# A change to a kernel

A Trainium2 kernel in raw Bass. Each change is traced through the code before it is run; then its result is given, and at the end why.

## The inputs

From the reference program:

~~~python
D_MODEL = 2048
BATCH = 1
SEQ = 512
DEPTH = 1
N_MIXERS = 4
N_HEADS = 16
HEAD_DIM = D_MODEL // N_HEADS
MLA_HEADS = 16
MLA_Q_LORA = 512
MLA_KV_LORA = 512
MLA_NOPE = 128
MLA_ROPE = 64
MLA_V = 128
ROPE_THETA = 10000.0
HGRN_EXPAND = 128
HGRN_HEADS = D_MODEL // HGRN_EXPAND
HGRN_KDIM = HGRN_EXPAND
HGRN_VDIM = D_MODEL // HGRN_HEADS
HGRN_CHUNK = 64
Q_BLOCK = 128
MOBA_BLOCK = 256
MOBA_TOPK = 3
MOBA_Q_CHUNK = 16
D_FF = 4 * D_MODEL
ALPHA = float((2 * DEPTH) ** 0.25)
BETA = float((8 * DEPTH) ** -0.25)
LN_EPS = 1e-5
RMS_EPS = 1e-6
N_MLA_LAYERS = len(range(0, DEPTH, N_MIXERS))
N_HGRN_LAYERS = len(range(1, DEPTH, N_MIXERS))
N_SB_LAYERS = len(range(2, DEPTH, N_MIXERS))
N_MOBA_LAYERS = len(range(3, DEPTH, N_MIXERS))
kernel_name = "hybrid_mla_hgrn2_stickbreak_moba_deepnorm"
F32 = jnp.float32
_drawn_inputs = setup_inputs
def setup_inputs(seed: int = 0) -> dict:
    key = jax.random.key(seed)
    ks = jax.random.split(key, 20)
    def dense(k, shape, fan_in, scale=1.0):
        return jax.random.normal(k, shape, F32) * (scale * fan_in ** -0.5)
    def gain(k, shape):
        return 1.0 + 0.05 * jax.random.normal(k, shape, F32)
    D = D_MODEL
    mla_in_w = MLA_Q_LORA + MLA_KV_LORA + MLA_ROPE
    return {
        "x": jax.random.normal(ks[0], (BATCH, SEQ, D), F32),
        "mla_w_in": dense(ks[1], (N_MLA_LAYERS, D, mla_in_w), D),
        "mla_q_norm": gain(ks[2], (N_MLA_LAYERS, MLA_Q_LORA)),
        "mla_kv_norm": gain(ks[3], (N_MLA_LAYERS, MLA_KV_LORA)),
        "mla_w_uq": dense(ks[4], (N_MLA_LAYERS, MLA_Q_LORA, MLA_HEADS * (MLA_NOPE + MLA_ROPE)), MLA_Q_LORA),
        "mla_w_ukv": dense(ks[5], (N_MLA_LAYERS, MLA_KV_LORA, MLA_HEADS * (MLA_NOPE + MLA_V)), MLA_KV_LORA),
        "mla_w_o": dense(ks[6], (N_MLA_LAYERS, MLA_HEADS * MLA_V, D), MLA_HEADS * MLA_V, BETA),
        "hgrn_w_in": dense(ks[7], (N_HGRN_LAYERS, D, 4 * D), D),
        "hgrn_lb_logits": 0.1 * jax.random.normal(ks[8], (DEPTH, D), F32),
        "hgrn_o_norm": gain(ks[9], (N_HGRN_LAYERS, D)),
        "hgrn_w_o": dense(ks[10], (N_HGRN_LAYERS, D, D), D, BETA),
        "sb_w_in": dense(ks[11], (N_SB_LAYERS, D, 3 * D), D),
        "sb_w_o": dense(ks[12], (N_SB_LAYERS, D, D), D, BETA),
        "moba_w_in": dense(ks[13], (N_MOBA_LAYERS, D, 3 * D), D),
        "moba_w_o": dense(ks[14], (N_MOBA_LAYERS, D, D), D, BETA),
        "ln_g": gain(ks[15], (DEPTH, 2, D)),
        "ln_b": 0.02 * jax.random.normal(ks[16], (DEPTH, 2, D), F32),
        "mlp_w1": dense(ks[17], (DEPTH, D, D_FF), D),
        "mlp_w2": dense(ks[18], (DEPTH, D_FF, D), D_FF, BETA),
    }
def setup_inputs(seed=0):
    import zlib
    import numpy as np
    out = dict(_drawn_inputs(seed))
    spreads = {}
    factors = {'mla_q_norm': 8.0, 'mla_kv_norm': 8.0}
    for name, (base, spread) in spreads.items():
        noise = np.random.default_rng([zlib.crc32(name.encode()), seed]).standard_normal(out[name].shape)
        drawn = base * np.exp(spread * noise) if base else spread * noise
        out[name] = __import__('jax').numpy.asarray(drawn.astype(out[name].dtype))
    for name, factor in factors.items():
        out[name] = (out[name] * factor).astype(out[name].dtype)
    return out
~~~

## The kernel

This version passes the check below. Parts that the changes do not touch are left out, as marked.

~~~python
import concourse.bass as bass
from concourse import mybir
from contextlib import ExitStack
P = 128
D = 2048
S = 512
KD = D // P
TT = S // P
LORA = 512
KL = LORA // P
HEADS = 16
PAIRS = HEADS // 2
NOPE, ROPE, VDIM = 128, 64, 128
FF = 4 * D
CHUNK = 8
CHUNKS = FF // P // CHUNK
CG = D // 512
ALPHA = 2.0 ** 0.25
SCALE = (NOPE + ROPE) ** -0.5
LN_EPS, RMS_EPS = 1e-5, 1e-6
MASKED = -1e30
HB = 1024
IN_TILES = 2 * KL + 1
IN_HB = 2 * IN_TILES
QKV_HB = 4
HB_QKV = IN_HB
HB_O = HB_QKV + QKV_HB * PAIRS
O_HB = CG * KD // 2
HB_MLP = HB_O + O_HB
UP_HB = 2 * CHUNK
DOWN_HB = CG * CHUNK // 2
MLP_HB = UP_HB + DOWN_HB
N_HB = HB_MLP + CHUNKS * MLP_HB
SLOTS = 4
RAWS = 2
SCORE_AT = {0: 0, 2: 128, 3: 512, 1: 1024}
PROB_T_AT = {0: 0, 1: 512, 3: 896, 2: 1024}
SCORE_COLS = 1280
def mla_mlp_program(nc, xT, x, w, const, gain, ln, out):
    f32, f32r = mybir.dt.float32, mybir.dt.float32r
    ALU, ACT, AX = mybir.AluOpType, mybir.ActivationFunctionType, mybir.AxisListType
    with ExitStack() as ctx:
        arena = ctx.enter_context(nc.sbuf_tensor("arena", [P, 53200], f32))
        base = nc.sbuf_base - 53200 * 4
        place = [base]
        def sb(name, shape, dt=f32, at=None):
            size = 4
            for n in shape[1:]:
                size *= n
            if at is None:
                at = place[0]
                place[0] += size
            assert at + size <= base + 53200 * 4, name
            return nc.alloc_sbuf_tensor_at(name, shape, dt, offset=at)
        def sem(name):
            return ctx.enter_context(nc.semaphore(name))
        act_hi, act_lo = sb("act_hi", [P, KD, S], f32r), sb("act_lo", [P, KD, S], f32r)
        mid_hi, mid_lo = sb("mid_hi", [P, 8, S], f32r), sb("mid_lo", [P, 8, S], f32r)
        raw = sb("raw", [P, RAWS, HB])
        w_hi, w_lo = sb("w_hi", [P, SLOTS, HB], f32r), sb("w_lo", [P, SLOTS, HB], f32r)
        table = sb("table", [P, 2 * P + 2 * S])
        ident = table[:, 0:P]
# ... lines 63 to 79 left out
        probs = sb("probs", [P, 2, SCORE_COLS])
        pt_hi = sb("pt_hi", [P, 2, SCORE_COLS], f32r)
        pt_lo = sb("pt_lo", [P, 2, SCORE_COLS], f32r)
        load_area = place[0]
        k_hi, k_lo = sb("k_hi", [P, 2, S], f32r), sb("k_lo", [P, 2, S], f32r)
        qr_hi, qr_lo = sb("qr_hi", [P, S], f32r), sb("qr_lo", [P, S], f32r)
        kr_hi, kr_lo = sb("kr_hi", [P, 2, S], f32r), sb("kr_lo", [P, 2, S], f32r)
        v_hi, v_lo = sb("v_hi", [P, TT, 2 * VDIM], f32r), sb("v_lo", [P, TT, 2 * VDIM], f32r)
        rot, swap = sb("rot", [P, S]), sb("swap", [P, S])
        q_hi, q_lo = act_hi[:, HEADS - 2:HEADS, :], act_lo[:, HEADS - 2:HEADS, :]
        x_raw = sb("x_raw", [P, KD, S], at=load_area)
        latent = sb("latent", [P, 2 * KL, S], at=overlay)
        square = sb("square", [P, KL, S], at=overlay + 4 * 2 * KL * S)
        diag = sb("diag", [P, TT, P], at=overlay + 4 * 3 * KL * S)
        rows = sb("rows", [P, TT, D], at=overlay)
        ln_rows = sb("ln_rows", [P, 4, D], at=overlay + 4 * TT * D)
        bank = ctx.enter_context(nc.psum_tensor("bank", [P, 8, 512], f32))
        def score_bank(h):
            return bank[:, 3 * h:3 * h + 3, :].rearrange("p b n -> p (b n)")
        x_loaded = [sem(f"x_loaded{i}") for i in range(KD // 2)]
        table_loaded, gains_loaded = sem("table_loaded"), sem("gains_loaded")
        rows_loaded = [sem(f"rows_loaded{t}") for t in range(TT)]
        ln_loaded = [sem(f"ln_loaded{i}") for i in range(4)]
        stored = [sem(f"stored{t}") for t in range(TT)]
        raw_loaded = [sem(f"raw_loaded{i}") for i in range(RAWS)]
        w_begun, w_hi_made, w_split, w_used = sem("w_begun"), sem("w_hi_made"), sem("w_split"), sem("w_used")
        x_hi_made, x_split = sem("x_hi_made"), sem("x_split")
        consts_made = sem("consts_made")
        in_done, latent_kept, squared = sem("in_done"), sem("latent_kept"), sem("squared")
        ssq_done, var_made, root_made, dve_chain = sem("ssq_done"), sem("var_made"), sem("root_made"), sem("dve_chain")
        diag_made, inv_spread = sem("diag_made"), sem("inv_spread")
        latent_scaled, latent_hi, latent_split = sem("latent_scaled"), sem("latent_hi"), sem("latent_split")
        rope_done, rope_swapped, rope_cosined = sem("rope_done"), sem("rope_swapped"), sem("rope_cosined")
        rope_sined, rope_rotated, rope_hi, rope_split = sem("rope_sined"), sem("rope_rotated"), sem("rope_hi"), sem("rope_split")
        zeroed = sem("zeroed")
        proj_done, proj_hi, proj_split = sem("proj_done"), sem("proj_hi"), sem("proj_split")
        scored, maxed, max_negated = sem("scored"), sem("maxed"), sem("max_negated")
        exped, sum_inverted, normed = sem("exped"), sem("sum_inverted"), sem("normed")
        transposed, pt_hi_made, pt_split = sem("transposed"), sem("pt_hi_made"), sem("pt_split")
        pv_done, o_hi_made, o_split = sem("pv_done"), sem("o_hi_made"), sem("o_split")
        block_done, rows_added, row_stats = sem("block_done"), sem("rows_added"), sem("row_stats")
        row_scaled, t_done, t_affine, t_hi, t_split = sem("row_scaled"), sem("t_done"), sem("t_affine"), sem("t_hi"), sem("t_split")
        residual_scaled, residual_made = sem("residual_scaled"), sem("residual_made")
        up_done, relu_made, hid_hi, hid_squared, hid_split = sem("up_done"), sem("relu_made"), sem("hid_hi"), sem("hid_squared"), sem("hid_split")
        out_gained, out_made = sem("out_gained"), sem("out_made")
        block = ctx.enter_context(nc.Block())
        @block.sync
        def _(sp):
            for n in range(RAWS):
                sp.dma_start(raw[:, n, :], w[n]).then_inc(raw_loaded[n], 16)
            with sp.Fori(1, N_HB // RAWS) as i:
                for s in range(RAWS):
                    sp.wait_ge(w_split, RAWS * i + s - RAWS + 1)
                    sp.dma_start(raw[:, s, :], w[bass.ds(RAWS * i + s, 1)].rearrange("o p n -> (o p) n"))\
                      .then_inc(raw_loaded[s], 16)
            for t in range(TT):
                sp.wait_ge(out_made, t + 1)
                sp.dma_start(out[t], rows[:, t, :]).then_inc(stored[t], 16)
            for t in range(TT):
                sp.wait_ge(stored[t], 16)
        @block.gpsimd
        def _(pool):
            def split(turn, s, ring_full):
                pool.wait_ge(raw_loaded[s % RAWS], 16 * (SLOTS // RAWS * turn + s // RAWS + 1))
                if ring_full:
                    pool.wait_ge(w_used, SLOTS * turn + s - SLOTS + 1)
                pool.sem_inc(w_begun, 1)
                pool.tensor_copy(w_hi[:, s, :], raw[:, s % RAWS, :]).then_inc(w_hi_made, 1)
                pool.wait_ge(w_hi_made, SLOTS * turn + s + 1)
                pool.tensor_tensor(w_lo[:, s, :], raw[:, s % RAWS, :], w_hi[:, s, :].bitcast(f32), ALU.subtract)\
                    .then_inc(w_split, 1)
            for s in range(SLOTS):
                split(0, s, False)
            with pool.Fori(1, N_HB // SLOTS) as turn:
                for s in range(SLOTS):
                    split(turn, s, True)
            for s in range(N_HB % SLOTS):
                split(N_HB // SLOTS, s, True)
        @block.scalar
        def _(act):
            for i in range(KD // 2):
                act.dma_start(x_raw[:, 2 * i:2 * i + 2, :], xT[:, 2 * i:2 * i + 2, :]).then_inc(x_loaded[i], 16)
            act.dma_start(table[:, :], const).then_inc(table_loaded, 16)
            act.dma_start(gains[:, :], gain).then_inc(gains_loaded, 16)
            for k in range(KD):
                act.wait_ge(x_loaded[k // 2], 16)
                act.activation(act_hi[:, k, :], x_raw[:, k, :], ACT.Copy).then_inc(x_hi_made, 1)
            act.wait_ge(table_loaded, 16)
            act.activation(ident_r[:, :], ident, ACT.Copy)
            act.activation(mask_r[:, :], mask, ACT.Copy).then_inc(consts_made, 1)
            def keep_latent(j):
                act.wait_ge(in_done, j + 1)
                if j == KL:
                    act.wait_ge(ssq_done, 1)
                act.activation(latent[:, j, :], bank[:, j % 2, :], ACT.Copy)
                act.activation(square[:, j % KL, :], bank[:, j % 2, :], ACT.Square).then_inc(latent_kept, 1)
            def root_of(n):
                act.wait_ge(var_made, n + 1)
                act.activation(root, ssq, ACT.Sqrt).then_inc(root_made, 1)
            def latent_his(g):
                for j in range(KL * g, KL * g + KL):
                    act.wait_ge(latent_scaled, j + 1)
                    act.activation(mid_hi[:, j, :], latent[:, j, :], ACT.Copy).then_inc(latent_hi, 1)
            def rope_swap(r):
                act.wait_ge(rope_done, r + 1)
                if r is not KEY:
                    act.wait_ge(rope_rotated, r)
                for q in range(4):
                    last = act.activation(swap[32 * q:32 * q + 32, :],
                                          bank[32 * (q ^ 1):32 * (q ^ 1) + 32, 0 if r is KEY else 6, :], ACT.Copy)
                last.then_inc(rope_swapped, 1)
            KEY = 0
            for j in range(KL):
                keep_latent(j)
            for j in range(KL, 6):
                keep_latent(j)
            root_of(0)
            latent_his(0)
            keep_latent(6)
            keep_latent(7)
            root_of(1)
            rope_swap(KEY)
            act.wait_ge(rope_rotated, 1)
            act.wait_ge(zeroed, 1)
            for h in range(2):
                half = slice(64 * h, 64 * h + 64)
                last = act.activation(kr_hi[half, h, :], rot[half, :], ACT.Copy)
            last.then_inc(rope_hi, 1)
            def proj_copy(pair, m, dst, b):
                act.wait_ge(proj_done, 6 * pair + m + 1)
                act.activation(dst, bank[:, b, :], ACT.Copy).then_inc(proj_hi, 1)
            def queries(pair):
                for h in range(2):
                    proj_copy(pair, h, q_hi[:, h, :], 6 + h)
                rope_swap(pair + 1)
            def rope_query_hi(pair):
                act.wait_ge(rope_rotated, pair + 2)
                act.activation(qr_hi[:, :], rot[:, :], ACT.Copy).then_inc(rope_hi, 1)
            def key(pair, h):
                proj_copy(pair, 2 + h, k_hi[:, h, :], 7 - h)
            def values(pair):
                for i in range(2):
                    proj_copy(pair, 4 + i, v_hi[:, 2 * i:2 * i + 2, :], 7 - i)
            def exps(pair, h):
                act.wait_ge(max_negated, 2 * pair + h + 1)
                for t in range(TT):
                    at, n = SCORE_AT[t], P * (t + 1)
                    last = act.activation(probs[:, h, at:at + n], score_bank(h)[:, at:at + n], ACT.Exp,
                                          bias=neg_max[:, h, t:t + 1], scale=SCALE, accum_out=row_sum[:, h, t:t + 1])
                last.then_inc(exped, 1)
            def prob_t_his(pair, h):
                act.wait_ge(transposed, 2 * pair + h + 1)
                for a, b in ((0, 512), (512, SCORE_COLS)):
                    act.activation(pt_hi[:, h, a:b], score_bank(h)[:, a:b], ACT.Copy).then_inc(pt_hi_made, 1)
            def head_out_hi(pair, h):
                act.wait_ge(pv_done, 2 * pair + h + 1)
                act.activation(act_hi[:, bass.ds(2 * pair + h, 1), :].rearrange("p o s -> p (o s)"), bank[:, 3 * h, :],
                               ACT.Copy).then_inc(o_hi_made, 1)
            def attention(pair, ahead):
                exps(pair, 0)
                exps(pair, 1)
                if ahead:
                    queries(pair + 1)
                prob_t_his(pair, 0)
                if ahead:
                    key(pair + 1, 0)
                    rope_query_hi(pair + 1)
                prob_t_his(pair, 1)
                if ahead:
                    key(pair + 1, 1)
                head_out_hi(pair, 0)
                head_out_hi(pair, 1)
                if ahead:
                    values(pair + 1)
            queries(0)
            rope_query_hi(0)
            latent_his(1)
            key(0, 0)
            key(0, 1)
            values(0)
            with act.Fori(0, PAIRS - 1) as pair:
                attention(pair, True)
            attention(PAIRS - 1, False)
            act.wait_ge(o_split, HEADS)
            for t in range(TT):
                act.dma_start(rows[:, t, :], x[t]).then_inc(rows_loaded[t], 16)
            for i in range(4):
                act.dma_start(ln_rows[:, i, :], ln[i].partition_broadcast(P)).then_inc(ln_loaded[i], 16)
            root_of(2)
            for k in range(KD):
                act.wait_ge(t_done, k + 1)
                if k >= 2:
                    act.wait_ge(t_split, k - 1)
                act.activation(two[:, k % 2, :], bank[:, 4 + k % 2, :], ACT.Identity,
                               scale=gains[:, 8 + k:9 + k], bias=gains[:, 8 + KD + k:9 + KD + k]).then_inc(t_affine, 1)
            def hidden(c, j):
                act.wait_ge(up_done, CHUNK * c + j + 1)
                b = j % 2
                if isinstance(c, int) and c == 0 and j < 2:
                    act.wait_ge(t_split, KD)
                else:
                    act.wait_ge(hid_squared, CHUNK * c + j - 1)
                act.activation(two[:, b, :], bank[:, 6 + b, :], ACT.Relu).then_inc(relu_made, 1)
                act.wait_ge(relu_made, CHUNK * c + j + 1)
                act.activation(mid_hi[:, j, :], two[:, b, :], ACT.Square).then_inc(hid_hi, 1)
            for j in range(CHUNK):
                hidden(0, j)
            with act.Fori(1, CHUNKS) as c:
                for j in range(CHUNK):
                    hidden(c, j)
            root_of(3)
            for t in range(TT):
                act.wait_ge(row_scaled, 2)
                act.activation(rows[:, t, :], rows[:, t, :], ACT.Identity, scale=rstd[:, t:t + 1],
                               bias=nmr[:, t:t + 1]).then_inc(out_gained, 1)
        @block.vector
        def _(dve):
            links = [0]
            def link(instruction):
                instruction.then_inc(dve_chain, 1)
                links[0] += 1
                dve.wait_ge(dve_chain, links[0])
            def inv_root(n, src, scale, eps):
                dve.tensor_scalar(ssq, src, scale, eps, ALU.mult, ALU.add).then_inc(var_made, 1)
                dve.wait_ge(root_made, n + 1)
                link(dve.reciprocal(inv, root))
                link(dve.tensor_tensor(tmp, inv, inv, ALU.mult))
                link(dve.tensor_tensor(tmp, tmp, ssq, ALU.mult))
                link(dve.tensor_scalar(tmp, tmp, -0.5, 1.5, ALU.mult, ALU.add))
                link(dve.tensor_tensor(rstd, inv, tmp, ALU.mult))
            dve.memset(ones[:, :], 1.0).then_inc(consts_made, 1)
            for k in range(KD):
                dve.wait_ge(x_hi_made, k + 1)
                dve.tensor_tensor(act_lo[:, k, :], x_raw[:, k, :], act_hi[:, k, :].bitcast(f32), ALU.subtract)\
                   .then_inc(x_split, 1)
            dve.wait_ge(x_split, KD)
# ... lines 316 to 319 left out
            def scale_latent(g):
                dve.wait_ge(ssq_done, g + 1)
                if g:
                    dve.wait_ge(inv_spread, g)
                inv_root(g, bank[:, 2, TT * g:TT * g + TT], 1.0 / LORA, RMS_EPS)
                for t in range(TT):
                    last = dve.tensor_scalar(diag[:, t, :], ident, rstd[:, t:t + 1], None, ALU.mult)
                last.then_inc(diag_made, 1)
                dve.wait_ge(inv_spread, g + 1)
                for j in range(KL * g, KL * g + KL):
                    dve.scalar_tensor_tensor(out=latent[:, j, :], in0=latent[:, j, :], scalar=gains[:, j:j + 1],
                                             in1=bank[:, 3, :], op0=ALU.mult, op1=ALU.mult).then_inc(latent_scaled, 1)
            def latent_los(g):
                for j in range(KL * g, KL * g + KL):
                    dve.wait_ge(latent_hi, j + 1)
                    dve.tensor_tensor(mid_lo[:, j, :], latent[:, j, :], mid_hi[:, j, :].bitcast(f32), ALU.subtract)\
                       .then_inc(latent_split, 1)
            KEY = 0
            def rotate(r, b):
                dve.wait_ge(rope_swapped, r + 1)
                if r is not KEY:
                    dve.wait_ge(rope_split, r)
                dve.tensor_tensor(rot[:, :], bank[:, b, :], rope_cos, ALU.mult).then_inc(rope_cosined, 1)
                dve.tensor_tensor(swap[:, :], swap[:, :], rope_sin, ALU.mult).then_inc(rope_sined, 1)
                dve.wait_ge(rope_cosined, r + 1)
                dve.wait_ge(rope_sined, r + 1)
                dve.tensor_tensor(rot[:, :], rot[:, :], swap[:, :], ALU.add).then_inc(rope_rotated, 1)
            dve.wait_ge(gains_loaded, 16)
            scale_latent(0)
            latent_los(0)
            scale_latent(1)
            rotate(KEY, 0)
            dve.wait_ge(rope_hi, 1)
            for h in range(2):
                half = slice(64 * h, 64 * h + 64)
                last = dve.tensor_tensor(kr_lo[half, h, :], rot[half, :], kr_hi[half, h, :].bitcast(f32), ALU.subtract)
            last.then_inc(rope_split, 1)
            def proj_rest(pair, m, lo, hi, b):
                dve.wait_ge(proj_hi, 6 * pair + m + 1)
                dve.tensor_tensor(lo, bank[:, b, :], hi.bitcast(f32), ALU.subtract).then_inc(proj_split, 1)
            def queries(pair):
                for h in range(2):
                    proj_rest(pair, h, q_lo[:, h, :], q_hi[:, h, :], 6 + h)
                rotate(pair + 1, 6)
            def rope_query_lo(pair):
                dve.wait_ge(rope_hi, pair + 2)
                dve.tensor_tensor(qr_lo[:, :], rot[:, :], qr_hi[:, :].bitcast(f32), ALU.subtract).then_inc(rope_split, 1)
            def key(pair, h):
                proj_rest(pair, 2 + h, k_lo[:, h, :], k_hi[:, h, :], 7 - h)
            def values(pair):
                for i in range(2):
                    part = slice(2 * i, 2 * i + 2)
                    proj_rest(pair, 4 + i, v_lo[:, part, :].rearrange("p t d -> p (t d)"),
                              v_hi[:, part, :].rearrange("p t d -> p (t d)"), 7 - i)
            def maxima(pair, h):
                dve.wait_ge(scored, 2 * pair + h + 1)
                for t in range(TT):
                    at, n = SCORE_AT[t], P * (t + 1)
                    last = dve.reduce_max(row_max[:, h, t:t + 1], score_bank(h)[:, at:at + n], AX.X)
                last.then_inc(maxed, 1)
                dve.wait_ge(maxed, 2 * pair + h + 1)
                dve.tensor_scalar(neg_max[:, h, :], row_max[:, h, :], -SCALE, None, ALU.mult).then_inc(max_negated, 1)
            def normalise(pair, h):
                dve.wait_ge(exped, 2 * pair + h + 1)
                dve.reciprocal(inv_sum[:, h, :], row_sum[:, h, :]).then_inc(sum_inverted, 1)
                dve.wait_ge(sum_inverted, 2 * pair + h + 1)
                for t in range(TT):
                    at, n = SCORE_AT[t], P * (t + 1)
                    last = dve.tensor_scalar(probs[:, h, at:at + n], probs[:, h, at:at + n], inv_sum[:, h, t:t + 1],
                                             None, ALU.mult)
                last.then_inc(normed, 1)
            def prob_t_los(pair, h):
                for i, (a, b) in enumerate(((0, 512), (512, SCORE_COLS))):
                    dve.wait_ge(pt_hi_made, 4 * pair + 2 * h + i + 1)
                    dve.tensor_tensor(pt_lo[:, h, a:b], score_bank(h)[:, a:b], pt_hi[:, h, a:b].bitcast(f32),
                                      ALU.subtract).then_inc(pt_split, 1)
            def head_out_lo(pair, h):
                dve.wait_ge(o_hi_made, 2 * pair + h + 1)
                head = bass.ds(2 * pair + h, 1)
                dve.tensor_tensor(act_lo[:, head, :].rearrange("p o s -> p (o s)"), bank[:, 3 * h, :],
                                  act_hi[:, head, :].rearrange("p o s -> p (o s)").bitcast(f32), ALU.subtract)\
                   .then_inc(o_split, 1)
            def attention(pair, ahead):
                maxima(pair, 0)
                maxima(pair, 1)
                normalise(pair, 0)
                normalise(pair, 1)
                if ahead:
                    queries(pair + 1)
                prob_t_los(pair, 0)
                if ahead:
                    key(pair + 1, 0)
                    rope_query_lo(pair + 1)
                prob_t_los(pair, 1)
                if ahead:
                    key(pair + 1, 1)
                head_out_lo(pair, 0)
                head_out_lo(pair, 1)
                if ahead:
                    values(pair + 1)
            queries(0)
            rope_query_lo(0)
            latent_los(1)
            key(0, 0)
            key(0, 1)
            values(0)
            with dve.Fori(0, PAIRS - 1) as pair:
                attention(pair, True)
            attention(PAIRS - 1, False)
            def row_bank(cg, t):
                return bank[:, t + (4 if cg % 2 == 0 else 0), :]
            def add_rows(rnd, cg):
                for t in range(TT):
                    dve.wait_ge(block_done, 16 * rnd + 4 * cg + t + 1)
                    part = rows[:, t, 512 * cg:512 * cg + 512]
                    scale = ALPHA if isinstance(rnd, int) and rnd == 0 else 1.0
                    dve.scalar_tensor_tensor(out=part, in0=part, scalar=scale, in1=row_bank(cg, t), op0=ALU.mult,
                                             op1=ALU.add).then_inc(rows_added, 1)
            def measure(rnd, cg):
                for t in range(TT):
                    dve.wait_ge(rows_added, 16 * rnd + 4 * cg + t + 1)
                    last = dve.bn_stats(stats[:, t, cg, :], rows[:, t, 512 * cg:512 * cg + 512])
                last.then_inc(row_stats, 1)
            def aggregate(n):
                dve.wait_ge(row_stats, 4 * n + 4)
                for t in range(TT):
                    last = dve.bn_aggr(moments[:, t, :], stats[:, t, :, :].rearrange("p c s -> p (c s)"))
                link(last)
                inv_root(2 + n, moments[:, :, 1], 1.0, LN_EPS)
                link(dve.tensor_tensor(tmp, moments[:, :, 0], rstd, ALU.mult))
                dve.tensor_scalar(nmr, tmp, -1.0, None, ALU.mult).then_inc(row_scaled, 1)
# ... lines 451 to 462 left out
            for k in range(KD):
# ... lines 464 to 466 left out
                dve.tensor_tensor(act_lo[:, k, :], two[:, k % 2, :], act_hi[:, k, :].bitcast(f32), ALU.subtract)\
                   .then_inc(t_split, 1)
            def hidden(c, j):
                b = bank[:, 6 + j % 2, :]
                dve.wait_ge(relu_made, CHUNK * c + j + 1)
                dve.scalar_tensor_tensor(out=b, in0=b, scalar=0.0, in1=two[:, j % 2, :], op0=ALU.max, op1=ALU.mult)\
                   .then_inc(hid_squared, 1)
                dve.wait_ge(hid_squared, CHUNK * c + j + 1)
                dve.wait_ge(hid_hi, CHUNK * c + j + 1)
                dve.tensor_tensor(mid_lo[:, j, :], b, mid_hi[:, j, :].bitcast(f32), ALU.subtract).then_inc(hid_split, 1)
            def residual(i):
                t, half = i // 2, slice(1024 * (i % 2), 1024 * (i % 2) + 1024)
                part = rows[:, t, half]
                dve.scalar_tensor_tensor(out=part, in0=part, scalar=ALPHA, in1=ln_rows[:, 0, half], op0=ALU.mult,
                                         op1=ALU.mult).then_inc(residual_scaled, 1)
                dve.wait_ge(residual_scaled, i + 1)
                dve.scalar_tensor_tensor(out=part, in0=ln_rows[:, 1, half], scalar=ALPHA, in1=part, op0=ALU.mult,
                                         op1=ALU.add).then_inc(residual_made, 1)
            dve.wait_ge(ln_loaded[0], 16)
            dve.wait_ge(ln_loaded[1], 16)
            dve.wait_ge(t_done, KD)
            for j in range(CHUNK):
                hidden(0, j)
                residual(j)
            dve.wait_ge(residual_made, 8)
            for cg in range(CG):
                add_rows(1, cg)
            with dve.Fori(1, CHUNKS - 1) as c:
                for j in range(CHUNK):
                    hidden(c, j)
                for cg in range(CG):
                    add_rows(c + 1, cg)
            for j in range(CHUNK):
                hidden(CHUNKS - 1, j)
            for cg in range(CG):
                add_rows(CHUNKS, cg)
                measure(CHUNKS, cg)
            aggregate(1)
            dve.wait_ge(ln_loaded[2], 16)
# ... lines 506 to 511 left out
        def _(pe):
            read_out = [0]
            def weights_read():
                read_out[0] += 1
            def product(out_, a_hi, a_lo, b_hi, b_lo, start, stop):
                first_pass = pe.matmul(out_, a_hi, b_hi, start=start, stop=False)
                if read_out[0]:
                    first_pass.then_inc(w_used, read_out[0])
                    read_out[0] = 0
                pe.matmul(out_, a_hi, b_lo, start=False, stop=False)
                return pe.matmul(out_, a_lo, b_hi, start=False, stop=stop)
            def stream_tile(n, slot, dst, ready=None):
                for half in range(2):
                    s = (slot + half) % SLOTS
                    pe.wait_ge(w_split, n + half + 1)
                    for kk in range(KD // 2):
                        k = half * KD // 2 + kk
                        if ready:
                            ready(k)
                        cols = slice(P * kk, P * kk + P)
                        last = product(dst, w_hi[:, s, cols], w_lo[:, s, cols], act_hi[:, k, :], act_lo[:, k, :],
                                       k == 0, k == KD - 1)
                    weights_read()
                return last
            def in_tile(j, b):
                if not (isinstance(j, int) and j < 2):
                    pe.wait_ge(latent_kept, j - 1)
                last = stream_tile(2 * j, 2 * b, bank[:, b, :])
                return last
            def sum_squares(g):
                pe.wait_ge(latent_kept, KL * g + KL)
                for t in range(TT):
                    for j in range(KL):
                        last = pe.matmul(bank[:, 2, TT * g + t:TT * g + t + 1], square[:, j, P * t:P * t + P], ones[:, 0:1],
                                         start=j == 0, stop=j == KL - 1)
                last.then_inc(ssq_done, 1)
            def spread_inverse(g):
                pe.wait_ge(diag_made, g + 1)
                if g:
                    pe.wait_ge(latent_scaled, KL)
                for t in range(TT):
                    last = pe.matmul(bank[:, 3, P * t:P * t + P], ones[:, :], diag[:, t, :], start=True, stop=True)
                last.then_inc(inv_spread, 1)
            for j in range(2):
                def x_ready(k, j=j):
                    if j == 0:
                        pe.wait_ge(x_split, k + 1)
                last = stream_tile(2 * j, 2 * j, bank[:, j, :], x_ready)
                last.then_inc(in_done, 1)
            with pe.Fori(1, 3) as i:
                for b in range(2):
                    in_tile(2 * i + b, b).then_inc(in_done, 1)
            pe.wait_ge(consts_made, 2)
            sum_squares(0)
            in_tile(6, 0).then_inc(in_done, 1)
            spread_inverse(0)
            in_tile(7, 1).then_inc(in_done, 1)
            pe.wait_ge(latent_kept, 7)
            def squares_midway(k):
                if k == 10:
                    sum_squares(1)
            stream_tile(16, 0, bank[:, 0, :], squares_midway).then_inc(rope_done, 1)
            def head_tile(pair, hb, at, lat, dst, width=P):
                s = (HB_QKV + hb) % SLOTS
                pe.wait_ge(w_split, HB_QKV + QKV_HB * pair + hb + 1)
                for k in range(KL):
                    cols = slice(at + width * k, at + width * k + P)
                    last = product(dst, w_hi[:, s, cols], w_lo[:, s, cols], mid_hi[:, lat + k, :], mid_lo[:, lat + k, :],
                                   k == 0, k == KL - 1)
                return last
            def first(pair):
                return isinstance(pair, int) and pair == 0
            def query(pair, h):
                if first(pair):
                    pe.wait_ge(latent_split, KL)
                else:
                    pe.wait_ge(proj_split, 6 * pair - h)
                last = head_tile(pair, 0, KL * P * h, 0, bank[:, 6 + h, :])
                last.then_inc(proj_done, 1)
                if h:
                    weights_read()
            def rope_query(pair):
                pe.wait_ge(proj_split, 6 * pair + 1)
                head_tile(pair, 1, 0, 0, bank[:, 6, :]).then_inc(rope_done, 1)
                weights_read()
            def key(pair, h):
                if h == 0:
                    if first(pair):
                        pe.wait_ge(latent_split, 2 * KL)
                    pe.wait_ge(proj_split, 6 * pair + 2)
                else:
                    pe.wait_ge(rope_rotated, pair + 2)
                head_tile(pair, 2, KL * P * h, KL, bank[:, 7 - h, :]).then_inc(proj_done, 1)
                if h:
                    weights_read()
            def value(pair, i):
                s = (HB_QKV + 3) % SLOTS
                pe.wait_ge(w_split, HB_QKV + QKV_HB * pair + 4)
                pe.wait_ge(proj_split, 6 * pair + 3 + i)
                for half in range(2):
                    tok = slice(P * (2 * i + half), P * (2 * i + half) + P)
                    for k in range(KL):
                        cols = slice(2 * VDIM * k, 2 * VDIM * k + 2 * VDIM)
                        last = product(bank[:, 7 - i, 256 * half:256 * half + 256], mid_hi[:, KL + k, tok],
                                       mid_lo[:, KL + k, tok], w_hi[:, s, cols], w_lo[:, s, cols], k == 0, k == KL - 1)
                last.then_inc(proj_done, 1)
                if i:
                    weights_read()
            def scores(pair, h):
# ... lines 621 to 625 left out
                for t in range(TT):
                    q, keys = slice(P * t, P * t + P), slice(0, P * (t + 1))
                    dst = score_bank(h)[:, SCORE_AT[t]:SCORE_AT[t] + P * (t + 1)]
                    product(dst, q_hi[:, h, q], q_lo[:, h, q], k_hi[:, h, keys], k_lo[:, h, keys], True, False)
                    product(dst, qr_hi[:, q], qr_lo[:, q], kr_hi[:, h, keys], kr_lo[:, h, keys], False, False)
                    last = pe.matmul(dst[:, P * t:P * t + P], ident_r[:, :], mask_r[:, :], start=False, stop=True)
                last.then_inc(scored, 1)
            def transpose_probs(pair, h):
                pe.wait_ge(normed, 2 * pair + h + 1)
                for k in range(TT):
                    for t in range(k, TT):
                        at = PROB_T_AT[k] + P * (t - k)
                        last = pe.transpose(score_bank(h)[:, at:at + P],
                                            probs[:, h, SCORE_AT[t] + P * k:SCORE_AT[t] + P * k + P], ident)
                last.then_inc(transposed, 1)
            def weigh_values(pair, h):
                if h == 0:
                    pe.wait_ge(proj_split, 6 * pair + 6)
                pe.wait_ge(pt_split, 4 * pair + 2 * h + 2)
                for k in range(TT):
                    at, n = PROB_T_AT[k], S - P * k
                    v = slice(VDIM * h, VDIM * h + VDIM)
                    last = product(bank[:, 3 * h, P * k:S], v_hi[:, k, v], v_lo[:, k, v], pt_hi[:, h, at:at + n],
                                   pt_lo[:, h, at:at + n], k == 0, k == TT - 1)
                last.then_inc(pv_done, 1)
            def attention(pair, ahead):
                scores(pair, 0)
                scores(pair, 1)
                if ahead:
                    query(pair + 1, 0)
                    query(pair + 1, 1)
                    rope_query(pair + 1)
                transpose_probs(pair, 0)
                if ahead:
                    key(pair + 1, 0)
                transpose_probs(pair, 1)
                if ahead:
                    key(pair + 1, 1)
                    value(pair + 1, 0)
                weigh_values(pair, 0)
                weigh_values(pair, 1)
                if ahead:
                    value(pair + 1, 1)
            query(0, 0)
            query(0, 1)
            spread_inverse(1)
            rope_query(0)
            key(0, 0)
            key(0, 1)
            value(0, 0)
            value(0, 1)
            attention(0, True)
            with pe.Fori(1, PAIRS - 1) as pair:
                attention(pair, True)
            attention(PAIRS - 1, False)
            def row_block(rnd, cg, parity, m, n, src_hi, src_lo, last_m):
                s = (HB_O + m) % SLOTS
                pe.wait_ge(w_split, n + 1)
                for t in range(TT):
                    dst = bank[:, t + (0 if parity else 4), :]
                    if m == 0 and not (isinstance(rnd, int) and rnd == 0 and cg < 2):
                        if parity == 0 and isinstance(cg, int) and cg == 0:
                            if t >= 2:
                                pe.wait_ge(hid_split, CHUNK * (rnd - 1) + 5 + t)
                        else:
                            pe.wait_ge(rows_added, 16 * rnd + 4 * cg - 8 + t + 1)
                    for kk in range(2):
                        k = 2 * m + kk
                        tok = slice(P * t, P * t + P)
                        cols = slice(512 * kk, 512 * kk + 512)
                        last = product(dst, src_hi[:, k, tok], src_lo[:, k, tok], w_hi[:, s, cols], w_lo[:, s, cols],
                                       k == 0, m == last_m and kk == 1)
                    if m == last_m:
                        last.then_inc(block_done, 1)
                weights_read()
            for cg in range(CG):
                for m in range(KD // 2):
                    if cg == 0 and m == KD // 2 - 1:
                        pe.wait_ge(o_split, HEADS)
                    row_block(0, cg, cg % 2, m, HB_O + KD // 2 * cg + m, act_hi, act_lo, KD // 2 - 1)
            def transpose_rows(k):
                if k % 4 == 0:
                    pe.wait_ge(normed, HEADS + k // 4 + 1)
                if k >= 2:
                    pe.wait_ge(t_split, k - 1)
                for t in range(TT):
                    last = pe.transpose(bank[:, 4 + k % 2, P * t:P * t + P], rows[:, t, P * k:P * k + P], ident)
                last.then_inc(t_done, 1)
            def up_tile(c, j, b, ready=None):
                if isinstance(j, int) and j < 2:
                    pe.wait_ge(rows_added, 16 * c + 12)
                else:
                    pe.wait_ge(hid_split, CHUNK * c + j - 1)
                n = HB_MLP + MLP_HB * c + 2 * j
                stream_tile(n, (HB_MLP + 2 * b) % SLOTS, bank[:, 6 + b, :], ready).then_inc(up_done, 1)
            def down(c):
                n = HB_MLP + MLP_HB * c + UP_HB
                for cg in range(CG):
                    for m in range(CHUNK // 2):
                        if cg == 0:
                            pe.wait_ge(hid_split, CHUNK * c + 2 * m + 2)
                        row_block(c + 1, cg, cg % 2, m, n + CHUNK // 2 * cg + m, mid_hi, mid_lo, CHUNK // 2 - 1)
            def first_ready(k):
                if k == 0:
                    transpose_rows(0)
                    transpose_rows(1)
                if k + 2 < KD:
                    transpose_rows(k + 2)
                pe.wait_ge(t_split, k + 1)
            up_tile(0, 0, 0, first_ready)
            up_tile(0, 1, 1)
            with pe.Fori(1, CHUNK // 2) as i:
                for b in range(2):
                    up_tile(0, 2 * i + b, b)
            down(0)
            with pe.Fori(1, CHUNKS) as c:
                for b in range(2):
                    up_tile(c, b, b)
                with pe.Fori(1, CHUNK // 2) as i:
                    for b in range(2):
                        up_tile(c, 2 * i + b, b)
                down(c)
def _stream(w_in, w_uq, w_ukv, w_o, w1, w2):
    import numpy as np
    out = np.zeros((N_HB, P, HB), np.float32)
    w_in = np.concatenate([w_in[:, :2 * LORA], w_in[:, 2 * LORA:], w_in[:, 2 * LORA:]], axis=1)
    out[:IN_HB] = w_in.reshape(2, KD // 2, P, IN_TILES, P).transpose(3, 0, 2, 1, 4).reshape(IN_HB, P, HB)
    qkv = out[HB_QKV:HB_O].reshape(PAIRS, QKV_HB, P, HB)
    uq = w_uq.reshape(KL, P, PAIRS, 2, NOPE + ROPE)
    qkv[:, 0] = uq[..., :NOPE].transpose(2, 1, 3, 0, 4).reshape(PAIRS, P, HB)
# ... lines 756 to 758 left out
    qkv[:, 3] = ukv[..., NOPE:].transpose(2, 1, 0, 3, 4).reshape(PAIRS, P, HB)
    out[HB_O:HB_MLP] = w_o.reshape(KD // 2, 2, P, CG, 512).transpose(3, 0, 2, 1, 4).reshape(O_HB, P, HB)
    mlp = out[HB_MLP:].reshape(CHUNKS, MLP_HB, P, HB)
    mlp[:, :UP_HB] = w1.reshape(2, KD // 2, P, CHUNKS, CHUNK, P).transpose(3, 4, 0, 2, 1, 5)\
        .reshape(CHUNKS, UP_HB, P, HB)
    mlp[:, UP_HB:] = w2.reshape(CHUNKS, CHUNK // 2, 2, P, CG, 512).transpose(0, 4, 1, 3, 2, 5)\
        .reshape(CHUNKS, DOWN_HB, P, HB)
    return out
def _tables():
    import numpy as np
    inv = (1.0 / (np.float32(10000.0) ** (np.arange(0, ROPE, 2, dtype=np.float32) / np.float32(ROPE)))).astype(np.float32)
    ang = inv[:, None] * np.arange(S, dtype=np.float32)[None, :]
    cos, sin = np.cos(ang).astype(np.float32), np.sin(ang).astype(np.float32)
    ident = np.eye(P, dtype=np.float32)
    mask = np.where(np.arange(P)[None, :] <= np.arange(P)[:, None], 0.0, MASKED).astype(np.float32)
    return np.ascontiguousarray(np.concatenate(
        [ident, mask, np.concatenate([cos] * 4), np.concatenate([-sin, sin] * 2)], axis=1))
def kernel(x, mla_w_in, mla_q_norm, mla_kv_norm, mla_w_uq, mla_w_ukv, mla_w_o,
           hgrn_w_in, hgrn_lb_logits, hgrn_o_norm, hgrn_w_o, sb_w_in, sb_w_o, moba_w_in, moba_w_o,
           ln_g, ln_b, mlp_w1, mlp_w2):
    import numpy as np
    import concourse.bacc as _bacc
    from concourse.bass_utils import run_bass_kernel_spmd as _run
    x = np.asarray(x)[0]
    arrays = {
# ... lines 784 to 790 left out
    }
    nc = _bacc.Bacc("TRN2", target_bir_lowering=False, num_devices=1)
    args = [nc.dram_tensor(name, a.shape, mybir.dt.float32, kind="ExternalInput").ap() for name, a in arrays.items()]
    out = nc.dram_tensor("out_rows", (TT, P, D), mybir.dt.float32, kind="ExternalOutput").ap()
# ... lines 795 to 798 left out
~~~

## The check

Each version is built for the chip and then run in the instruction-level simulator with its race detector on. The run must end, and the outputs must be finite and agree with the reference within bounds. A version can fail by a data race, a semaphore race, a deadlock, NaN or inf, wrong values, a read of memory that it has not written, or a refusal by the build. The simulator fills memory that was never written with NaN and refuses most reads of bytes that still belong to an earlier tile. The race detector takes semaphore waits and drains, with what follows from them, as order. Queue order serves between TensorE's matmuls and transposes, except in the row-tile case below; on another engine it does not order a compute instruction's write after an earlier compute instruction's read, whatever the distance. It also counts as data races, when nothing orders them, two engines on one PSUM bank and 32-partition quadrant, reads included; two matmuls from different row tiles of one tiling mode into one bank and quadrant; and two Pool instructions in which different Q7 cores both read or both write the same 16 partitions, the cores being counted from each operand's start partition. A wait on an engine's compute instruction covers its earlier compute instructions. Most reads of SBUF or PSUM bytes last written under another tensor's name are refused, padding included.

## Change 1, to the kernel above

~~~diff
--- before.py
+++ after.py
@@ -102,7 +102,7 @@
         ln_loaded = [sem(f"ln_loaded{i}") for i in range(4)]
         stored = [sem(f"stored{t}") for t in range(TT)]
         raw_loaded = [sem(f"raw_loaded{i}") for i in range(RAWS)]
-        w_begun, w_hi_made, w_split, w_used = sem("w_begun"), sem("w_hi_made"), sem("w_split"), sem("w_used")
+        w_hi_made, w_split, w_used = sem("w_hi_made"), sem("w_split"), sem("w_used")
         x_hi_made, x_split = sem("x_hi_made"), sem("x_split")
         consts_made = sem("consts_made")
         in_done, latent_kept, squared = sem("in_done"), sem("latent_kept"), sem("squared")
@@ -139,40 +139,43 @@
                 sp.wait_ge(stored[t], 16)
         @block.gpsimd
         def _(pool):
-            def split(turn, s, ring_full):
-                pool.wait_ge(raw_loaded[s % RAWS], 16 * (SLOTS // RAWS * turn + s // RAWS + 1))
-                if ring_full:
-                    pool.wait_ge(w_used, SLOTS * turn + s - SLOTS + 1)
-                pool.sem_inc(w_begun, 1)
-                pool.tensor_copy(w_hi[:, s, :], raw[:, s % RAWS, :]).then_inc(w_hi_made, 1)
+            def rest(turn, s):
                 pool.wait_ge(w_hi_made, SLOTS * turn + s + 1)
                 pool.tensor_tensor(w_lo[:, s, :], raw[:, s % RAWS, :], w_hi[:, s, :].bitcast(f32), ALU.subtract)\
                     .then_inc(w_split, 1)
-            for s in range(SLOTS):
-                split(0, s, False)
-            with pool.Fori(1, N_HB // SLOTS) as turn:
+            with pool.Fori(0, N_HB // SLOTS) as turn:
                 for s in range(SLOTS):
-                    split(turn, s, True)
+                    rest(turn, s)
             for s in range(N_HB % SLOTS):
-                split(N_HB // SLOTS, s, True)
+                rest(N_HB // SLOTS, s)
         @block.scalar
         def _(act):
             for i in range(KD // 2):
                 act.dma_start(x_raw[:, 2 * i:2 * i + 2, :], xT[:, 2 * i:2 * i + 2, :]).then_inc(x_loaded[i], 16)
             act.dma_start(table[:, :], const).then_inc(table_loaded, 16)
             act.dma_start(gains[:, :], gain).then_inc(gains_loaded, 16)
+            def weights(n, turns=0):
+                s = n % SLOTS
+                act.wait_ge(raw_loaded[s % RAWS], 16 * (SLOTS // RAWS * turns + n // RAWS + 1))
+                if n >= SLOTS:
+                    act.wait_ge(w_used, SLOTS * turns + n - SLOTS + 1)
+                act.activation(w_hi[:, s, :], raw[:, s % RAWS, :], ACT.Copy).then_inc(w_hi_made, 1)
             for k in range(KD):
+                if k % 4 == 0:
+                    weights(k // 4)
                 act.wait_ge(x_loaded[k // 2], 16)
                 act.activation(act_hi[:, k, :], x_raw[:, k, :], ACT.Copy).then_inc(x_hi_made, 1)
             act.wait_ge(table_loaded, 16)
             act.activation(ident_r[:, :], ident, ACT.Copy)
             act.activation(mask_r[:, :], mask, ACT.Copy).then_inc(consts_made, 1)
             def keep_latent(j):
+                weights(2 * j + SLOTS)
                 act.wait_ge(in_done, j + 1)
                 if j == KL:
                     act.wait_ge(ssq_done, 1)
                 act.activation(latent[:, j, :], bank[:, j % 2, :], ACT.Copy)
                 act.activation(square[:, j % KL, :], bank[:, j % 2, :], ACT.Square).then_inc(latent_kept, 1)
+                weights(2 * j + SLOTS + 1)
             def root_of(n):
                 act.wait_ge(var_made, n + 1)
                 act.activation(root, ssq, ACT.Sqrt).then_inc(root_made, 1)
@@ -198,7 +201,10 @@
             keep_latent(6)
             keep_latent(7)
             root_of(1)
+            weights(HB_QKV + 2)
             rope_swap(KEY)
+            weights(HB_QKV + 3)
+            latent_his(1)
             act.wait_ge(rope_rotated, 1)
             act.wait_ge(zeroed, 1)
             for h in range(2):
@@ -211,15 +217,20 @@
             def queries(pair):
                 for h in range(2):
                     proj_copy(pair, h, q_hi[:, h, :], 6 + h)
+                weights(HB_QKV + QKV_HB, pair)
                 rope_swap(pair + 1)
+                weights(HB_QKV + QKV_HB + 1, pair)
             def rope_query_hi(pair):
                 act.wait_ge(rope_rotated, pair + 2)
                 act.activation(qr_hi[:, :], rot[:, :], ACT.Copy).then_inc(rope_hi, 1)
             def key(pair, h):
                 proj_copy(pair, 2 + h, k_hi[:, h, :], 7 - h)
+                if h:
+                    weights(HB_QKV + QKV_HB + 2, pair)
             def values(pair):
                 for i in range(2):
                     proj_copy(pair, 4 + i, v_hi[:, 2 * i:2 * i + 2, :], 7 - i)
+                weights(HB_QKV + QKV_HB + 3, pair)
             def exps(pair, h):
                 act.wait_ge(max_negated, 2 * pair + h + 1)
                 for t in range(TT):
@@ -253,7 +264,6 @@
                     values(pair + 1)
             queries(0)
             rope_query_hi(0)
-            latent_his(1)
             key(0, 0)
             key(0, 1)
             values(0)
@@ -265,6 +275,9 @@
                 act.dma_start(rows[:, t, :], x[t]).then_inc(rows_loaded[t], 16)
             for i in range(4):
                 act.dma_start(ln_rows[:, i, :], ln[i].partition_broadcast(P)).then_inc(ln_loaded[i], 16)
+            with act.Fori(0, O_HB // SLOTS) as turn:
+                for s in range(SLOTS):
+                    weights(HB_O + SLOTS + s, turn)
             root_of(2)
             for k in range(KD):
                 act.wait_ge(t_done, k + 1)
@@ -275,6 +288,7 @@
             def hidden(c, j):
                 act.wait_ge(up_done, CHUNK * c + j + 1)
                 b = j % 2
+                weights(HB_MLP + 2 * j + SLOTS, MLP_HB // SLOTS * c)
                 if isinstance(c, int) and c == 0 and j < 2:
                     act.wait_ge(t_split, KD)
                 else:
@@ -282,11 +296,16 @@
                 act.activation(two[:, b, :], bank[:, 6 + b, :], ACT.Relu).then_inc(relu_made, 1)
                 act.wait_ge(relu_made, CHUNK * c + j + 1)
                 act.activation(mid_hi[:, j, :], two[:, b, :], ACT.Square).then_inc(hid_hi, 1)
-            for j in range(CHUNK):
-                hidden(0, j)
-            with act.Fori(1, CHUNKS) as c:
+                weights(HB_MLP + 2 * j + SLOTS + 1, MLP_HB // SLOTS * c)
+            def chunk(c, last=False):
                 for j in range(CHUNK):
                     hidden(c, j)
+                for m in range(DOWN_HB - (SLOTS if last else 0)):
+                    weights(HB_MLP + UP_HB + m + SLOTS, MLP_HB // SLOTS * c)
+            chunk(0)
+            with act.Fori(1, CHUNKS - 1) as c:
+                chunk(c)
+            chunk(CHUNKS - 1, last=True)
             root_of(3)
             for t in range(TT):
                 act.wait_ge(row_scaled, 2)
@@ -349,6 +368,7 @@
             latent_los(0)
             scale_latent(1)
             rotate(KEY, 0)
+            latent_los(1)
             dve.wait_ge(rope_hi, 1)
             for h in range(2):
                 half = slice(64 * h, 64 * h + 64)
@@ -419,7 +439,6 @@
                     values(pair + 1)
             queries(0)
             rope_query_lo(0)
-            latent_los(1)
             key(0, 0)
             key(0, 1)
             values(0)
@@ -666,9 +685,9 @@
                 weigh_values(pair, 1)
                 if ahead:
                     value(pair + 1, 1)
+            spread_inverse(1)
             query(0, 0)
             query(0, 1)
-            spread_inverse(1)
             rope_query(0)
             key(0, 0)
             key(0, 1)
~~~

### Trace

1. The hunks, in order.
- The `w_begun` semaphore goes.
- Pool's `split` becomes `rest`: it waits on `w_hi_made`, writes `w_lo` and increments `w_split`. Its loop now runs from turn 0.
- Scalar gains `weights(n, turns)`: it waits on `raw_loaded` and `w_used`, writes `w_hi` and increments `w_hi_made`. Calls go into the x loop and `keep_latent`.
- Calls for half-blocks 20 and 21 go around `rope_swap(KEY)`, and `latent_his(1)` moves there.
- Calls go into `queries`, `key` and `values`, and the old `latent_his(1)` goes.
- A Fori of `O_HB // SLOTS` turns of four calls goes in before `root_of(2)`.
- `hidden` gains two calls, and `chunk` adds the down-projection ones.
- Vector moves `latent_los(1)` to after `rotate(KEY, 0)`.
- TensorE moves `spread_inverse(1)` before `query(0, 0)`.

2. Constants: IN_HB = 18, HB_QKV = 18, HB_O = 18 + 32 = 50, O_HB = 32, HB_MLP = 82, MLP_HB = 32 and N_HB = 82 + 8·32 = 338. Pool's count is 84·4 + 2 = 338.

3. Does Scalar make each half-block once, in order?
- The x loop makes 0..3, and `keep_latent(0..7)` makes 4..19. Then come 20 and 21.
- Pair p makes 22+4p .. 25+4p, so pair 7 ends at 53.
- The O loop makes 54+4·turn+s, which is 54..85.
- Chunk 0 makes 86..101 in `hidden` and 102..117 after it. Chunk 1 begins at 118. The last chunk stops at 82+224+16+11+4 = 337.
- The sequence is complete. The `raw_loaded` target is 16·(n_total//2 + 1), which matches the loads.

4. Are the buffers ordered with the copy on Scalar?
- Pool's read of `raw` follows `w_hi_made`, which follows Scalar's `raw_loaded` wait.
- SP reloads a raw slot after `w_split`, which follows both readers.
- Scalar's rewrite of a `w_hi` slot waits for `w_used`. TensorE raises that after waiting for `w_split`, so Pool's old read of `w_hi` and the old matmuls are both covered.
- Pool's rewrite of `w_lo` inherits the same chain through `w_hi_made`.
- Scalar writes f32r in SBUF here as it does for `act_hi`, an operand that the engine can write. No printed line still names `w_begun`.

5. The important detail of `w_used`: `weights_read()` only adds to `read_out`. The increment rides on the first matmul of the next `product`. So `w_used >= m` needs half-block m-1 to be read and also a further product to have begun. Each `weights(n)` therefore waits for the first product after half-block n-4.

6. Input phase.
- `keep_latent(0)` waits `w_used` >= 1, met by the first product of half-block 1. Its second call waits for 2, met by half-block 2.
- `keep_latent(1)` ends on `w_used` >= 4, from tile 2's first product. That needs `latent_kept` >= 1 and half-block 4, both already supplied.
- `keep_latent(4)` waits for `ssq_done`, after tile 5. Tile 5 needs half-blocks 10 and 11, made in `keep_latent(3)`.
- `keep_latent(7)` ends on `w_used` >= 16, from the first product of half-block 16. That one needs `latent_kept` >= 7 and half-block 16, both there.
- No cycle here.

7. The moved pieces.
- `weights(21)` needs `w_used` >= 18, from `query(0, 0)`. Before it stands `spread_inverse(1)`, which needs `diag_made` >= 2 (after `root_of(1)`, already issued) and `latent_scaled` >= 4.
- Bank 3 is free by that `latent_scaled` wait, which covers Vector's earlier read.
- `latent_his(1)` then gets `latent_scaled` 5..8. Vector's `latent_los(1)` follows `rotate(KEY, 0)`, and Scalar's `rope_rotated` wait is met before Vector needs `rope_hi`.
- This part closes.

8. Attention, first and middle pairs.
- `weights(22)` needs `w_used` >= 19, from `rope_query(0)`. That waits for `proj_split` >= 1, fed by copies already issued.
- `weights(23)` needs `key(0, 0)`, whose `latent_split` >= 8 and `proj_split` >= 2 are supplied. `weights(24)` needs `value(0, 0)`, which has half-block 21.
- `weights(25)` needs the first product of `scores(0, 0)`, whose leading lines are left out.
- For pair 3, the call in `queries(4)` after `rope_swap` needs `key(4, 0)`. TensorE reaches it after `transpose_probs(3, 0)`, which needs only `normed` from exps already done.
- No cycle shows.

9. The O loop. At turn 0, s = 0, `weights(54, 0)` waits `w_used` >= 51, from half-block 51's first product. At turn 4, s = 0, half-block 70 waits for 67. Besides `w_split`, TensorE needs only `rows_added` there, which Vector supplies from `block_done` and the row loads issued before the loop.
The last trip is turn 7, s = 3, with n = 57 as passed. The wait is 4·7 + 57 - 4 + 1 = 82.

10. Who brings `w_used` to 82? Reads of half-blocks 0..81 make 18 + 32 + 32 = 82 `weights_read` calls. The 82nd, after the last `row_block` of round 0, stays pending in `read_out`. Its carrier is the first `product` of `up_tile(0, 0, 0, first_ready)`. No printed line between them issues another product.

11. Can that product issue while Scalar stands in `weights(85)`?
- `stream_tile` runs `if ready: ready(k)` before `product`.
- `first_ready(0)` calls `transpose_rows(0)`, which waits `normed` >= HEADS + 1. It ends with `pe.wait_ge(t_split, k + 1)`, that is, `t_split` >= 1.
- `t_split` comes from Vector's subtraction on `two[:, k % 2, :]`, which Scalar writes in its `t_affine` loop.
- Vector's row scale also comes from `inv_root(2 + n, ...)`, which waits `root_made` >= 3, from Scalar's `root_of(2)`.
- Both `root_of(2)` and the `t_affine` loop stand after the O loop in Scalar's stream.
- Vector's lines 451-462 and 464-466 are left out, but the printed `t_split` data still needs Scalar's `two`.

12. So Scalar waits for `w_used` 82, TensorE waits for the layer norm's `t_split` before the matmul that carries it, and the layer norm waits for Scalar. Pool has nothing past half-block 84 to do and raises no `w_used`. The Trainium skill says that engines run separate instruction streams and synchronise through semaphores, and nothing releases this cycle. Formerly Pool sat in that wait alone while Scalar was free.

13. The later calls, briefly. `hidden(0, 0)` asks for half-block 86 and `w_used` >= 83, from half-block 83's first product, which stands before `up_done`. That would close if reached. The last chunk's stop at 337 keeps the final waits attainable.

14. Forecast: the orderings of step 4 hold, so no race is expected earlier. The stop at `weights(85)` is certain on every schedule, because it depends on counts and program order. The run should hang between attention and the MLP, with no output stored.

Verdict before the run: it deadlocks (chance of passing: 3 in 100).

### Result

The version deadlocked.

~~~text
DeadlockException: Deadlock detected!
simulate(): machine quiescent with 54 timeline(s) still parked — deadlock:
  core 0 I-139: parked on SemWait { wait: SyncWait { sync_type: semaphore, id: 124, ant_name: Some("w_hi_made"), wait_mode: sem_ge_reg, wait_value: None, wait_reg: Some("Pool_tmp_136") }, receive_overhead_ns: 35 }
  core 0 I-1515: parked on SemWait { wait: SyncWait { sync_type: semaphore, id: 135, ant_name: Some("root_made"), wait_mode: sem_ge_imm, wait_value: Some(3), wait_reg: None }, receive_overhead_ns: 7 }
[cut]
~~~

## Why change 1 failed

Another version passed the same check. Against the failing version:

~~~diff
--- before.py
+++ after.py
@@ -275,9 +275,11 @@
                 act.dma_start(rows[:, t, :], x[t]).then_inc(rows_loaded[t], 16)
             for i in range(4):
                 act.dma_start(ln_rows[:, i, :], ln[i].partition_broadcast(P)).then_inc(ln_loaded[i], 16)
-            with act.Fori(0, O_HB // SLOTS) as turn:
+            with act.Fori(0, O_HB // SLOTS - 1) as turn:
                 for s in range(SLOTS):
                     weights(HB_O + SLOTS + s, turn)
+            for n in range(HB_MLP, HB_MLP + SLOTS - 1):
+                weights(n)
             root_of(2)
             for k in range(KD):
                 act.wait_ge(t_done, k + 1)
@@ -285,6 +287,8 @@
                     act.wait_ge(t_split, k - 1)
                 act.activation(two[:, k % 2, :], bank[:, 4 + k % 2, :], ACT.Identity,
                                scale=gains[:, 8 + k:9 + k], bias=gains[:, 8 + KD + k:9 + KD + k]).then_inc(t_affine, 1)
+                if k == 3:
+                    weights(HB_MLP + SLOTS - 1)
             def hidden(c, j):
                 act.wait_ge(up_done, CHUNK * c + j + 1)
                 b = j % 2
~~~

The printed code gives the cycle. In the failing version Scalar runs all eight turns of `act.Fori(0, O_HB // SLOTS)` before `root_of(2)`. The last call, for half-block 85, waits for `w_used` >= 82. Half-blocks 0..81 are 82 reads, but `product` posts a read only on the next product's first matmul. For the 82nd that is the first product of `up_tile(0, 0, 0, first_ready)`, and `first_ready(0)` first waits for `normed` and `t_split` >= 1. These need Vector's layer norm and Scalar's `two`, both behind `root_of(2)`.

The message shows Vector parked on `root_made` 3. Pool is parked on `w_hi_made`, its value in a register, so likely half-block 85. Scalar's own wait is not printed.

In the first kernel Pool made this wait, leaving Scalar free. The repair ends the loop at half-block 81. Its three calls for 82..84 wait for `w_used` 79..81, all posted inside round 0. The call for 85 moves behind `k == 3`. `t_done` 4 needs `transpose_rows(3)`, issued after the carrying product. That cures the cycle. A chip would hang too (not run): the Trainium skill's hang page lists unsatisfiable semaphore waits as a cause.

The trace in hindsight. The forecast was right. Steps 9 to 12 decided it: the last trip's target recounts as 4·7 + 57 - 4 + 1 = 82, the reads as 18 + 32 + 32 = 82, and the 82nd increment rides on a product behind `first_ready(0)`. The message's `root_made` 3 settles that Scalar never reached `root_of(2)`. Step 9 rested on left-out lines for Vector's round-0 `rows_added`, step 8 for the start of `scores`, and step 11 for the row scaling. Reaching the third root suggests that the earlier phases of steps 6 to 8 do not block. The orderings of step 4 are borne out only in the simulator, by the passing version, which keeps them.

To carry over. When a ring-refill wait moves from a dedicated engine to one that also feeds the consumer, find the exact instruction that posts the awaited count, including a count deferred to the next product, and check that nothing before that instruction needs work queued behind the wait.
